# A change to a kernel

A Trainium2 kernel in raw Bass. Each change is traced through the code before it is run; then its result is given, and at the end why.

## The inputs

From the reference program:

~~~python
D_MODEL = 1024
BATCH = 1
SEQ = 512
DEPTH = 1
D_MIX = 2 * D_MODEL
D_CONV = D_MIX // 2
D_LRU = D_MIX - D_CONV
CONV_GROUPS = 8
LRU_HEADS = 8
LRU_HEAD_DIM = D_LRU // LRU_HEADS
CONV_KERNEL = 31
SHORT_CONV = 4
LRU_C = 8.0
D_IN = 3 * D_CONV + 2 * D_LRU
EPS = 1e-6
N_META = 16
GRID_W = 64
Q_BLOCK = 128
ROPE_THETA = 10000.0
MLA_HEADS = 4
Q_LORA = 256
KV_LORA = 128
NOPE_DIM = 128
ROPE_DIM = 64
V_DIM = 128
QK_DIM = NOPE_DIM + ROPE_DIM
GQA_HEADS = 4
GQA_KV_HEADS = 2
GQA_DIM = 128
AXIAL_HALF = GQA_DIM // 2
MLA_WIDTH = MLA_HEADS * V_DIM
GQA_WIDTH = GQA_HEADS * GQA_DIM
MIX_WIDTH = MLA_WIDTH + GQA_WIDTH
IN_SPLITS = (Q_LORA, KV_LORA, ROPE_DIM, GQA_HEADS * GQA_DIM, GQA_KV_HEADS * GQA_DIM, GQA_KV_HEADS * GQA_DIM)
IN_COLS = sum(IN_SPLITS)
IN_OFFSETS = tuple(int(o) for o in np.cumsum(IN_SPLITS)[:-1])
N_EXPERTS = 32
TOP_K = 4
D_FF = D_MODEL
SWIGLU_LIMIT = 7.0
SWIGLU_ALPHA = 1.702
RMS_EPS = 1e-6
LN_EPS = 1e-5
DEEPNORM_ALPHA = (2.0 * DEPTH) ** 0.25
def setup_inputs(seed=0):
    out = dict(first_inputs(seed))
    for name, value in second_inputs(seed + 1).items():
        if name != "x":
            out[name + "_2"] = value
    return out
def setup_inputs(seed=0):
    import zlib
    import numpy as np
    out = dict(_drawn_inputs(seed))
    spreads = {}
    factors = {'dw_b': 4.444,
     'cln_b': 6.888,
     'pw2_b': 3.803,
     'br': 8.0,
     'bi': 4.67,
     'g_q_a_2': 4.67,
     'g_q_gqa_2': 5.606,
     'g_k_gqa_2': 5.089,
     'b_router_2': 3.538,
     'b_gate_up_2': 8.0,
     'b_down_2': 6.41,
     'ln2_b_2': 2.853}
    for name, (base, spread) in spreads.items():
        noise = np.random.default_rng([zlib.crc32(name.encode()), seed]).standard_normal(out[name].shape)
        drawn = base * np.exp(spread * noise) if base else spread * noise
        out[name] = __import__('jax').numpy.asarray(drawn.astype(out[name].dtype))
    for name, factor in factors.items():
        out[name] = (out[name] * factor).astype(out[name].dtype)
    return out
~~~

## The kernel

This version passes the check below. Parts that the changes do not touch are left out, as marked.

~~~python
from contextlib import ExitStack
import math
import concourse.bass as bass
from concourse import mybir
F32 = mybir.dt.float32
F32R = mybir.dt.float32r
I32 = mybir.dt.int32
U32 = mybir.dt.uint32
ALU = mybir.AluOpType
ACT = mybir.ActivationFunctionType
AX = mybir.AxisListType
P = 128
D = 1024
KD = D // P
# ... lines 15 to 26 left out
HM = 4
NOPE, ROPE = 128, 64
# ... lines 29 to 35 left out
for _name, _n in (("c", 8), ("norm_g", 8), ("mod_b", 16), ("cln_g", 8), ("cln_b", 8), ("pw2_b", 8), ("sc_b", 8),
                  ("br", 8), ("bi", 8), ("lam", 8), ("dw_b", 8), ("sc_w", 8 * STAPS), ("dw_w", 8 * TAPS),
# ... lines 38 to 54 left out
PLAIN = (0, 3, 4, 5, 6)
PARTED = [n for n in range(N_IN) if n not in PLAIN]
N_INR = len(PARTED)
N_SPLIT = N_INR + N_PW2 + N_OUT + N_IN2
# ... lines 59 to 87 left out
    def link(self, ins):
        self.go(ins)
        self.wait()
def program(nc, a, out, h1_dram, y_dram):
    slot_rows = nc.dram_tensor("slot_rows", (P * BLOCKS, 2), F32, kind="Internal").ap()
    slot_blocks = slot_rows.rearrange("(p b) w -> p b w", b=BLOCKS)
    with ExitStack() as ctx:
        sems = {}
        def sig(name):
            if name not in sems:
                sems[name] = ctx.enter_context(nc.semaphore(name))
            return sems[name]
# ... lines 100 to 109 left out
        aTs = sb("aTs", [P, 2, KD, P], F32R)
# ... lines 111 to 126 left out
        def ch(name, k=0, n=1):
            o = CHAN[name][0] + k
            return chan[:, o:o + n]
# ... lines 130 to 146 left out
        hT = m1.take(KD, T)
# ... lines 148 to 178 left out
        hT_hi, hT_low = halves(flat[0]) + halves(flat[1]), halves(hT_rest) + [bgu[:, q * T:(q + 1) * T] for q in range(4)]
# ... lines 180 to 183 left out
        scs_hi = hT_hi
# ... lines 185 to 286 left out
        c_act, c_sig, lam_abs, lam_e, lam_neg = (col(n, 8) for n in ("c_act", "c_sig", "lam_abs", "lam_e", "lam_neg"))
        rate, nrate, lam_z, shift, gain = (col(n, 8) for n in ("rate", "nrate", "lam_z", "shift", "gain"))
# ... lines 289 to 323 left out
        def split_count(s):
            return N_INR + s + 1
        def ring_tile(s):
            if s >= -1:
                return T_PW2 + s
            return T_IN + PARTED[s + N_INR]
        def last_use(n):
            if n < T_GATE and n - T_IN in PLAIN:
                return sig("u_ready"), 2 * (n - T_IN) + 2
            if n < T_GATE:
                return sig("w_lo"), PARTED.index(n - T_IN) + 1
# ... lines 335 to 384 left out
        def split_free(eng, s):
            n = s - N_PW2 - N_OUT
            if s - 2 < -N_INR:
# ... lines 388 to 396 left out
        def split_done(eng, s):
            if s < 0:
                eng.wait_ge(sig("u_ready"), 2 * PARTED[s + N_INR] + 2)
# ... lines 400 to 423 left out
        def _(sp):
            sp.dma_start(chan[:], a["chan"]).then_inc(sig("chan_in"), 16)
            for k in range(KD):
                sp.dma_start(hT[:, k, :], a["xT"][k * P:(k + 1) * P, :]).then_inc(sig("xT_in") if k < KD // 2 else xT_rest, 16)
# ... lines 428 to 482 left out
                    sp.wait_ge(*last_use(max(n for n in range(N_PHASE1) if n % RING1 == j)))
                elif j == RING1:
                    sp.wait_ge(sig("o_used"), TC + 2)
                elif j >= SLOTS:
                    sp.wait_ge(sig("lo_ready"), LEAD + (j - SLOTS + 1))
                expert_tile(j, 0)
            sp.wait_ge(sig("list_ready"), 4)
            n_items = sp.value_load(nint[0:1, 0:1], min_val=E, max_val=E + 16)
            with sp.Fori(1, n_items) as i:
                e = sp.value_load(eint[0:1, bass.ds(i, 1)], min_val=0, max_val=E - 1)
                for j in range(EXPERT_TILES):
                    before = (i - 1) if j < SLOTS else i
                    wait_alone(sp, sig("lo_ready"), sp.to_reg(before * PAIRS + (LEAD + (j - SLOTS) % EXPERT_TILES + 1)))
                    expert_tile(j, e)
            wait_alone(sp, sig("lo_ready"), n_items * PAIRS)
            sp.wait_ge(sig("rows_added"), 1)
            for t in range(TC):
                sp.dma_start(ybuf[t], y_dram[t * P:(t + 1) * P, :]).then_inc(sig(f"side{t}_in"), 16)
            for t in range(TC - 1):
                sp.wait_ge(sig("out_ready"), t + 1)
                sp.dma_start(out[t * P:(t + 1) * P, :], ybuf[t]).then_inc(sig("out_written"), 16)
            for q in range(2):
                sp.wait_ge(sig("ln2_vec"), TC + 1 + q)
                sp.dma_start(out[T - P:T, q * 512:(q + 1) * 512], ybuf[TC - 1][:, q * 512:(q + 1) * 512]).then_inc(sig("out_written"), 16)
            sp.wait_ge(sig("out_written"), 16 * (TC + 1))
        @block.gpsimd
        def _(pool):
            nc.gpsimd.memset(crep[:, 0, :], 1.0 / D).then_inc(sig("crep"), 1)
            nc.gpsimd.memset(v[:, :, 0:TAPS - 1], 0.0).then_inc(sig("pads_zero"), 1)
# ... lines 512 to 518 stand in the diff
            for q in range(19, 0, -2):
                pst.link(G.tensor_tensor(se, se, zz, ALU.mult))
                pst.link(G.tensor_scalar(se, se, 1.0 / q, None, ALU.add))
            pst.link(G.tensor_tensor(se, se, z_, ALU.mult))
            pst.link(G.tensor_scalar(zz, lam_neg, 0.0, 8.0, ALU.max, ALU.mult))
            pst.link(G.tensor_scalar(se, se, 16.0, None, ALU.mult))
# ... lines 525 to 531 stand in the diff
            pool.wait_ge(sig("mod_used"), MOD_DONE[-1])
            pool.dma_start(gates_w[:, 0:KD, :], a["wr"].rearrange("h d e -> d h e")).then_inc(sig("gates_in"), 16)
            pool.dma_start(gates_w[:, KD:, :], a["wi"].rearrange("h d e -> d h e")).then_inc(sig("gates_in"), 16)
            pool.wait_ge(sig("slots_made"), 2)
            pool.dma_start(slot_blocks, fill).then_inc(sig("slots_stored"), 16)
            pool.dma_start(slot_s, fill[:, 0, :]).then_inc(sig("slot_s_in"), 16)
            for j in range(KD):
                for q in range(1, FIRST_TAPS[j]):
                    at = ADDED[j] + q - 1
                    pool.wait_ge(sig("tap_made"), MADE[j] + q + 1)
                    if at > 0:
                        pool.wait_ge(sig("tap_added"), at)
                    G.tensor_tensor(vc[:, j, :], vc[:, j, :], tap_out[:, at % 4, :], ALU.add).then_inc(sig("tap_added"), 1)
            pool.wait_ge(sig("slots_stored"), 16)
            pool.wait_ge(sig("u_taken"), N_IN)
            pool.dma_start(gate1[:], a["rows"][:, ROWS["gate_b"]:ROWS["gate_b"] + D].partition_broadcast(P)).then_inc(sig("gateb_in"), 16)
            pool.dma_start(x2[:], a["x"].rearrange("(t p) d -> p t d", p=P)).then_inc(sig("xtok_in"), 16)
            pool.wait_ge(sig("pw2_ready"), 2 * N_PW2)
            pool.dma_start(rows1.rearrange("p a b -> p (a b)"),
                           a["rows"][:, ROWS["final_g"]:ROWS["final_g"] + 3 * D].partition_broadcast(P)).then_inc(sig("rows1_in"), 16)
            pool.dma_start(h[0:META, TC, :], a["meta_tokens_2"][:, :]).then_inc(sig("meta_in"), 16)
            def load_rows(dst, name, n, signal):
                pool.dma_start(dst, a["rows"][:, ROWS[name]:ROWS[name] + n].partition_broadcast(P)).then_inc(signal, 16)
            pool.wait_ge(sig("h_ready"), LC)
            pool.dma_start(tab[:, 0:TC, :], a["tab"][0:T, :].rearrange("(t p) n -> p t n", p=P)).then_inc(sig("tab_in"), 16)
            pool.dma_start(tab[0:META, TC, :], a["tab"][T:L, :]).then_inc(sig("tab_in"), 16)
            load_rows(qk_rows[:], "g_qk", 2 * P + E, sig("rows2_in"))
            pool.wait_ge(sig("o_taken"), 8 * TC)
            pool.dma_start(wrouter, a["w_router_2"].rearrange("(k p) e -> p k e", p=P)).then_inc(sig("router_in"), 16)
            load_rows(ln_rows[:, 0, :], "ln1_g", D, sig("ln_rows_in"))
# ... lines 562 to 658 left out
        def _(pe):
# ... lines 660 to 871 left out
            def first_products(part):
                w = first_tile.rearrange("p (k n) -> p k n", k=KD)
                for half in range(2):
                    for k in range(4 * part, 4 * part + 4):
                        if half == 0:
                            pe.wait_ge(sig("hT"), k + 1)
                        i = mm(ps[:, half, :], w[:, k, half * P:(half + 1) * P], hT[:, k, :], start=(k == 0), stop=(k == KD - 1))
# ... lines 879 to 883 left out
            mod_columns(1)
            first_products(1)
            def split_tile(s):
                pe.wait_ge(sig("w_hi"), split_count(s))
                pe.wait_ge(sig("w_lo"), split_count(s))
                return split_parts(s)
            THREE = ((0, 0), (1, 0), (0, 1))
            def gate_rows(n):
                if n == 0:
                    pe.wait_ge(sig("crep"), KD + 1)
                wait_tile(pe, T_GATE + n)
                w = tile(T_GATE + n).rearrange("p (k n) -> p k n", k=2)
                for kk in range(2):
                    k = 2 * n + kk
                    for half in range(2):
                        i = mm(ps[:, 6 + half, :], crep[:, k, :], w[:, kk, half * 512:(half + 1) * 512],
                               start=(k == 0), stop=(k == KD - 1))
                i.then_inc(sig("gate_used"), 1)
            for n in range(1, N_IN):
                if n >= 2:
                    pe.wait_ge(sig("u_taken"), n - 1)
                dst = [ps[:, 2 * (n % 2) + half, :] for half in range(2)]
                if n in PLAIN:
                    wait_tile(pe, T_IN + n)
                    w = tile(T_IN + n).rearrange("p (k n) -> p k n", k=KD)
                    for half in range(2):
                        for k in range(KD):
                            i = mm(dst[half], w[:, k, half * P:(half + 1) * P], hT[:, k, :], start=(k == 0), stop=(k == KD - 1))
                        i.then_inc(sig("u_ready"), 1)
                else:
                    w = [x.rearrange("p (k n) -> p k n", k=KD) for x in split_tile(PARTED.index(n) - N_INR)]
                    for half in range(2):
                        for k in range(KD):
                            for w_ in range(2):
                                mm(dst[half], w[w_][:, k, half * P:(half + 1) * P], hT_hi[k], start=(k == 0 and w_ == 0), stop=False)
                    for half in range(2):
                        for k in range(KD):
                            if n == PARTED[0] and half == 0:
                                pe.wait_ge(sig("hT_low"), k + 1)
                            i = mm(dst[half], w[0][:, k, half * P:(half + 1) * P], hT_low[k], start=False, stop=(k == KD - 1))
                        i.then_inc(sig("u_ready"), 1)
                if 9 <= n <= 16:
                    lru_gates(pe, n - 9)
                if n == 18:
                    channel_mean(pe)
                    for g in range(N_GATE):
                        if g == 3:
                            channel_var(pe)
                        gate_rows(g)
            pe.wait_ge(sig("u_taken"), N_IN - 1)
            for n in range(N_PW2):
                if n == 1:
                    pe.wait_ge(sig("u_taken"), N_IN)
                w = [x.rearrange("p (k n) -> p k n", k=KD) for x in split_tile(n)]
                for half in range(2):
                    m = 2 * n + half
                    if m >= 4:
                        pe.wait_ge(sig("yconv"), m - 3)
                    for k in range(KD):
                        if m == 0:
                            pe.wait_ge(sig("v_pass"), 3 * KD + k + 1)
                        for w_, x_ in THREE:
                            i = mm(ps[:, m % 4, :], w[w_][:, k, half * P:(half + 1) * P], (vc_hi, vc_lo)[x_][k],
                                   start=(k == 0 and (w_, x_) == (0, 0)), stop=(k == KD - 1 and (w_, x_) == (0, 1)))
                    i.then_inc(sig("pw2_ready"), 1)
            pe.wait_ge(sig("gate1"), 2)
# ... lines 950 to 1132 left out
            pe.wait_ge(sig("o_taken"), 8 * TC - 1)
            for t in range(TC - 1):
                mixed(0, t)
            turn_o(TC - 1)
            pe.wait_ge(sig("o_taken"), 8 * TC)
            mixed(1, 0)
            mixed(0, 3).then_inc(sig("o_used"), 1)
            mixed(2, 0)
            mixed(1, 1)
            mixed(3, 0).then_inc(sig("o_used"), 1)
            mixed(2, 1)
            mixed(3, 1).then_inc(sig("o_used"), 1)
            mixed(1, 2)
            turn_h1(0)
            mixed(2, 2)
            logits(0)
            mixed(3, 2).then_inc(sig("o_used"), 1)
            mixed(1, 3)
            mixed(2, 3).then_inc(sig("o_used"), 1)
            mixed(3, 3).then_inc(sig("o_used"), 1)
            turn_h1(1)
            turn_h1(2)
            logits(1)
            logits(2)
            turn_h1(3)
            logits(3)
            experts(pe)
        @block.scalar
        def _(act):
            A = nc.scalar.activation
# ... lines 1163 to 1169 stand in the diff
                act.wait_ge(sig("xT_in") if k < KD // 2 else xT_rest, 16 * (KD // 2))
                if k >= 2:
                    act.wait_ge(sig("xsq_summed"), k - 1)
                A(rep[:, k % 2, :], hT[:, k, :], ACT.Square).then_inc(sig("xsq"), 1)
            act.wait_ge(sig("xsq_summed"), KD)
            act.wait_ge(sig("const_in"), 16)
            st.link(A(rep[:, 0, :], ps[:, 4, :], ACT.Ln, bias=cst("eps6")))
            A(rep[:, 1, :], rep[:, 0, :], ACT.Exp, scale=-0.5).then_inc(sig("rstd"), 1)
            def lru_act(j):
                r, ig, s, al = (lru[:, q, :] for q in range(4))
                b = 4 + 2 * (j % 2)
                act.wait_ge(sig("gates_ps"), j + 1)
                if j == 0:
                    act.wait_ge(sig("rate"), 1)
                if j >= 1:
                    act.wait_ge(sig("ylru"), j)
                A(r, ps[:, b, :], ACT.Sigmoid, bias=ch("br", j)).then_inc(sig("gates_taken"), 1)
                A(ig, ps[:, b + 1, :], ACT.Sigmoid, bias=ch("bi", j)).then_inc(sig("gates_taken"), 1)
                act.wait_ge(sig("gates_taken"), 2 * j + 2)
                st.go(A(s, r, ACT.Tanh, scale=rate[:, j:j + 1]))
                nc.scalar.preload_act_table_set("natural_log_exp_and_others")
                A(al, r, ACT.Exp, scale=nrate[:, j:j + 1]).then_inc(sig("a_ready"), 1)
                st.wait()
                act.wait_ge(sig("a_ready"), j + 1)
                st.link(A(r, s, ACT.Ln, bias=cst("tiny")))
                A(s, s, ACT.Ln, bias=ONE).then_inc(sig("logs"), 1)
                act.wait_ge(sig("logd"), j + 1)
                A(r, r, ACT.Exp, scale=0.5, bias=cst("hln2")).then_inc(sig("mult"), 1)
            def gate_sig(n):
                b = 2 * (n % 2)
                act.wait_ge(sig("u_ready"), 2 * n + 2)
                if n >= 2:
                    act.wait_ge(sig("u_taken"), n - 1)
                A(sgt[:, n % 2, :], ps[:, b + 1, :], ACT.Sigmoid).then_inc(sig("u_sig"), 1)
                if n >= 16:
                    if n < 18:
                        act.wait_ge(sig("ylru"), n - 9)
                    A(lsil[:, n % 2, :], ps[:, b, :], ACT.Sigmoid).then_inc(sig("u_sig2"), 1)
            def weights_high(s):
                wait_tile(act, ring_tile(s))
                split_free(act, s)
                if s - 2 >= -N_INR:
                    act.wait_ge(sig("w_lo"), split_count(s - 2))
                c_ = slice(0, split_wide(s))
                A(split_parts(s)[0][:, c_], tile(ring_tile(s))[:, c_], ACT.Copy).then_inc(sig("w_hi"), 1)
            def short_start(j):
                if j >= 2:
                    act.wait_ge(sig("xs"), j - 1)
                st.link(A(lxb[:, j % 2, STAPS - 1:], ps[:, 2 * (j % 2), :], ACT.Copy))
                if j >= 2:
# ... lines 1220 to 1230 stand in the diff
                    short_start(n - 8)
                if 5 <= n < KD:
                    weights_high(n + 2 - N_IN)
                if n < KD:
                    for q in range(FIRST_TAPS[n]):
                        src, w = v[:, n, q:q + T], ch("dw_w", n * TAPS + q)
                        if q == 0:
                            act.wait_ge(sig("u_taken"), n + 1)
                            A(vc[:, n, :], src, ACT.Identity, scale=w, bias=ch("dw_b", n)).then_inc(sig("tap_made"), 1)
                        else:
                            at = ADDED[n] + q - 1
                            if at >= 4:
                                act.wait_ge(sig("tap_added"), at - 3)
                            A(tap_out[:, at % 4, :], src, ACT.Copy, scale=w).then_inc(sig("tap_made"), 1)
                if 8 <= n < 17:
                    weights_high(n + 2 - N_IN)
                if 9 <= n <= 16:
                    lru_act(n - 9)
            for k in range(4, KD):
                act.wait_ge(sig("ylru"), KD)
                A(ylru_hi[k], ylru[:, k, :], ACT.Copy).then_inc(sig("parts_hi"), 1)
            gate_sig(18)
            for k in range(KD):
                act.wait_ge(sig("v_pass"), k + 1)
                A(v_tmp[:, k, :], vc[:, k, :], ACT.Square).then_inc(sig("v_act"), 1)
            weights_high(-1)
            weights_high(0)
            act.wait_ge(sig("vsq_summed"), 1)
            nc.scalar.preload_act_table_set("natural_log_exp_and_others")
            st.link(A(rep[:, 0, :], ps[:, 5, :], ACT.Ln, bias=cst("eps6")))
            A(rep[:, 1, :], rep[:, 0, :], ACT.Exp, scale=-0.5).then_inc(sig("rstd"), 1)
            for k in range(KD):
                act.wait_ge(sig("v_pass"), KD + k + 1)
                A(v_tmp[:, k, :], vc[:, k, :], ACT.Sigmoid, bias=ch("cln_b", k)).then_inc(sig("v_act"), 1)
            for k in range(KD):
                act.wait_ge(sig("v_pass"), 2 * KD + k + 1)
                A(vc_hi[k], vc[:, k, :], ACT.Copy).then_inc(sig("v_act"), 1)
            gate_sig(N_IN - 1)
            weights_high(1)
            for n in range(N_PW2):
                for m in (2 * n, 2 * n + 1):
# ... lines 1272 to 1274 left out
                    A(scs_hi[m], scs[:, m, :], ACT.Copy).then_inc(sig("parts_hi"), 1)
                weights_high(n + 2)
            split_done(act, N_PW2 - 1)
            for k in range(4):
                A(ylru_hi[k], ylru[:, k, :], ACT.Copy).then_inc(sig("parts_hi"), 1)
            for s in range(N_PW2 + 2, N_PW2 + N_OUT):
                weights_high(s)
# ... lines 1282 to 1286 left out
            def h_rstd(i):
# ... lines 1288 to 1291 left out
                A(emb_rstd[0:r, t:t + 1], emb_ln[0:r, t:t + 1], ACT.Exp, scale=-0.5).then_inc(sig("emb_rstd"), 1)
            def h_out(i):
                t = ORDER[i]
                for q in range(2):
                    act.wait_ge(sig("hT2_ps"), max(2 * i + q + 1, 2))
                    A(hz[t][:, 0, 4 * q:4 * q + 4, :], turned_h(i, q), ACT.Copy).then_inc(sig("hT2"), 1)
            def z_out(unit):
# ... lines 1299 to 1302 left out
                A(z[0:r, t, :], ps[0:r, Z_BANK[unit], 0:wd], ACT.Copy).then_inc(sig("z"), 1)
            def z_rstd(unit):
                g, t = Z_UNITS[unit]
                c_ = slice(9 * t + (0, 3, 7)[g], 9 * t + (3, 7, 9)[g])
                act.wait_ge(sig("z_ss"), unit + 1)
                st.link(A(z_ln[:, c_], z_ss[:, c_], ACT.Ln, scale=1.0 / P, bias=cst("eps6")))
                A(z_ss[:, c_], z_ln[:, c_], ACT.Exp, scale=-0.5).then_inc(sig("z_rstd"), 1)
            def a_out(o):
# ... lines 1311 to 1314 left out
                if t < TC:
                    for k in range(2):
                        st.go(A(qanT[:, k, tk], ps[:, 0, k * P:(k + 1) * P], ACT.Copy, scale=ch("g_q_a", k)))
                st.link(A(kvanT[:, tk], ps[:, 0, 2 * P:2 * P + r], ACT.Copy, scale=ch("g_kv_a")))
                A(krT[:, tk], ps[:, 0, 3 * P:3 * P + r], ACT.Copy).then_inc(sig("turned"), 1)
            def b_out(t):
                act.wait_ge(sig("turned_ps"), AT_B + t + 1)
                A(qgT[:, :, t * P:(t + 1) * P], ps[:, 1, :].rearrange("p (h n) -> p h n", h=4), ACT.Copy).then_inc(sig("turned"), 1)
            def c_out(t):
                r = rows_of(t)
                act.wait_ge(sig("turned_ps"), AT_C + t + 1)
                A(kgT[:, :, t * P:t * P + r], ps[:, 2 + t % 2, 0:256].rearrange("p (h n) -> p h n", h=2)[:, :, 0:r], ACT.Copy).then_inc(sig("turned"), 1)
# ... lines 1327 to 1329 left out
            weights_high(W_Z)
# ... lines 1331 to 1335 left out
            weights_high(W_Z + 1)
# ... lines 1337 to 1347 left out
            weights_high(W_Z + 2)
            z_out(3)
            weights_high(W_Z + 3)
            z_out(4)
            weights_high(W_Z + 4)
# ... lines 1353 to 1366 left out
            weights_high(W_Z + 5)
# ... lines 1368 to 1382 left out
            for j in range(HM):
                act.wait_ge(sig("qkn_ps"), j + 1)
                A(qnT[:, j, :], ps[:, BANK_QN[j], :], ACT.Copy).then_inc(sig("qkn"), 1)
            def values_out(t):
                r = rows_of(t)
                act.wait_ge(sig("vm_ps"), t + 1)
                A(vm[0:r, t, :], ps[0:r, BANK_QN[t] if t < TC else 2, :], ACT.Copy).then_inc(sig("vm"), 1)
            for t in range(LC):
                c_out(t)
                if t < HM:
                    act.wait_ge(sig("qkn_ps"), HM + t + 1)
                    A(knT[:, t, 0:T], ps[:, BANK_QN[t], :], ACT.Copy).then_inc(sig("qkn"), 1)
# ... lines 1395 to 1397 left out
            A(knT[:, :, T:L], ps[:, 3, 0:HM * META].rearrange("p (h n) -> p h n", h=HM), ACT.Copy).then_inc(sig("qkn"), 1)
            values_out(TC)
            for t in range(TC):
                act.wait_ge(sig("qpT_ps"), t + 1)
                for first, part in qpT[t]:
                    A(part, rope_ps(t, first, part), ACT.Copy).then_inc(sig("qkn"), 1)
            def probs(u):
                hh, qt = UNITS[u]
                scale = (NOPE + ROPE) ** -0.5 if hh < HM else P ** -0.5
# ... lines 1407 to 1409 left out
                A(pr[:, u % 2, :].rearrange("p (a b) -> p a b", a=2), ps[:, 2 * (u % 2):2 * (u % 2) + 2, 0:HALF], ACT.Exp,
                  bias=nmaxs[:, u:u + 1], scale=scale, accum_out=psums[:, u:u + 1]).then_inc(sig("prob"), 1)
            def turned(u):
# ... lines 1413 to 1415 left out
                A(pT[:, u % 2, 0:T], ps[:, 4, :], ACT.Copy).then_inc(sig("probT"), 1)
                A(pT[0:META, u % 2, T:LC * P], ps[0:META, 5, 0:P], ACT.Copy).then_inc(sig("probT"), 1)
            def mix_high(i):
# ... lines 1419 to 1425 left out
                A(dst[:, kk * 512:(kk + 1) * 512], tile(T_O + n)[:, kk * 512:(kk + 1) * 512], ACT.Copy,
                  scale=ch("g_o", 4 * (n // 2) + kk)).then_inc(sig("w_hi"), 1)
            def o_scale(t):
# ... lines 1429 to 1431 left out
                c_ = slice(2 * t, 2 * t + 2)
                st.link(A(o_ln[:, c_], o_ss[:, c_], ACT.Ln, scale=1.0 / 512, bias=cst("eps6")))
                A(o_rstd[:, c_], o_ln[:, c_], ACT.Exp, scale=-0.5).then_inc(sig("o_rstd"), 1)
            def oT_high(t):
                act.wait_ge(sig("oT_ps"), t + 1)
                for q in range(2):
                    A(oT[t][:, 0, 4 * q:4 * q + 4, :], ps[:, TURN_BANK[t] + q, :].rearrange("p (k n) -> p k n", k=4), ACT.Copy).then_inc(sig("oT"), 1)
            def h1_rstd(t):
                act.wait_ge(sig("ln_var"), t + 1)
                st.link(A(ln_ln[:, t:t + 1], bn_mv[:, t, 1:2], ACT.Ln, bias=cst("eps5")))
                A(ln_rstd[:, t:t + 1], ln_ln[:, t:t + 1], ACT.Exp, scale=-0.5).then_inc(sig("ln_rstd"), 1)
            def h1_out(t):
                act.wait_ge(sig("h1T_ps"), t + 1)
                for q in range(2):
                    A(h1T[:, t % 2, 4 * q:4 * q + 4, :], ps[:, OUT_BANK[t] + q, :].rearrange("p (k n) -> p k n", k=4), ACT.Copy).then_inc(sig("h1T"), 1)
# ... lines 1447 to 1466 left out
            A(bgu[:], bgu_raw, ACT.Copy).then_inc(sig("bgu_hi"), 1)
            act.wait_ge(sig("bias_in"), 48)
            A(bdown, bdown_raw, ACT.Copy).then_inc(sig("bgu_hi"), 1)
# ... lines 1470 to 1476 left out
            def gate_exp(t):
                act.wait_ge(sig("best"), t + 1)
                A(gates[:, t, :], v8[:, t, 0:TOPK], ACT.Exp, bias=nv0[:, t:t + 1], accum_out=gsum[:, t:t + 1]).then_inc(sig("gate_exp"), 1)
# ... lines 1480 to 1486 left out
            A(gT, ps[:, 5, :], ACT.Copy).then_inc(sig("gT"), 1)
            def high(x, q, bank, signal):
                A(x[:, 0, 4 * q:4 * q + 4, :], ps[:, bank, :].rearrange("p (k n) -> p k n", k=4), ACT.Copy).then_inc(signal, 1)
# ... lines 1490 to 1494 left out
            def output(n):
# ... lines 1496 to 1498 left out
                A(ysb, ps[:, 4:6, :].rearrange("p a b -> p (a b)"), ACT.Copy, scale=gate_s[:]).then_inc(sig("y_ready"), 1)
            with act.Fori(0, n_items) as i:
                def split_high(lo, hi):
                    for c in range(lo, hi):
# ... lines 1503 to 1508 left out
                        A(split[:, 0, c % SPLITS, :], chunk(c), ACT.Copy).then_inc(sig("hi_ready"), 1)
                def sigmoid(half):
                    act.wait_ge(sig("lo_used"), i * PAIRS + (4 * (half + 1) + SPLITS // 2))
                    gu = ps[:, 2 * half:2 * half + 2, :].rearrange("p b (n o) -> p (b n) o", o=2)
                    A(glu[:, half, :], gu[:, :, 0], ACT.Relu, scale=-1.0, bias=top).then_inc(sig("glu_ready"), 1)
                    act.wait_ge(sig("glu_ready"), i * 2 + (half + 1))
                    A(gsig[:, half, :], glu[:, half, :], ACT.Sigmoid, scale=-SWALPHA, bias=sig_top).then_inc(sig("gsig_ready"), 1)
# ... lines 1516 to 1518 left out
                sigmoid(0)
                split_high(12, 16)
                act.wait_ge(sig("at_ps"), i * 2 + 1)
                high(aTs, 0, 6, sig("at_hi"))
                split_high(16, 19)
                sigmoid(1)
                split_high(19, 22)
                act.wait_ge(sig("at_ps"), i * 2 + 2)
                high(aTs, 1, 6, sig("at_hi"))
                for q in range(2):
                    act.wait_ge(sig("xt_ps"), i * 2 + 3 + q)
                    high(xTs, q, 7 - 6 * q, sig("xt_hi"))
                split_high(22, 24)
            act.wait_ge(sig("acc"), 2 * TC)
            act.wait_ge(sig("lo_used"), n_items * PAIRS + SPLITS // 2)
            act.wait_ge(sig("slot_s_in"), n_items * 16 + 16)
            A(y_last[0], ps[:, 4:6, :].rearrange("p a b -> p (a b)"), ACT.Copy, scale=gate_s[:]).then_inc(sig("y_ready"), 1)
            nc.scalar.preload_act_table_set("natural_log_exp_and_others")
            def last_rstd(t):
                act.wait_ge(sig("ln_var"), TC + t + 1)
                st.link(A(ln_ln[:, t:t + 1], bn_mv[:, t, 1:2], ACT.Ln, bias=cst("eps5")))
                A(ln_rstd[:, t:t + 1], ln_ln[:, t:t + 1], ACT.Exp, scale=-0.5).then_inc(sig("ln_rstd"), 1)
            for t in range(TC - 1):
                last_rstd(t)
                act.wait_ge(sig("ln2_vec"), t + 1)
                act.wait_ge(sig("ln_rstd"), TC + t + 1)
                A(ybuf[t], ybuf[t], ACT.Copy, scale=ln_rstd[:, t:t + 1]).then_inc(sig("ln2_normed"), 1)
            last_rstd(TC - 1)
        @block.vector
        def _(dve):
# ... lines 1549 to 1558 stand in the diff
                if i > 0:
                    dve.wait_ge(sig("mod_used"), MOD_DONE[i - 1])
                for kk in range(2):
                    k = 2 * (i % 4) + kk
                    src = mod_tile(i)[:, kk * D:(kk + 1) * D]
                    if k == 0:
                        st.link(V.tensor_scalar(mod_acc[:, c0:c0 + D], src, c_act[:, k:k + 1], None, ALU.mult))
                    elif k < KD - 1:
                        j = V.scalar_tensor_tensor(mod_acc[:, c0:c0 + D], src, c_act[:, k:k + 1], mod_acc[:, c0:c0 + D], ALU.mult, ALU.add)
                        if kk == 1:
                            j.then_inc(sig("mod_used"), 1)
                        else:
                            st.link(j)
                    else:
                        for q in range(4):
                            c_ = slice(c0 + q * 256, c0 + (q + 1) * 256)
                            V.scalar_tensor_tensor(mod_acc[:, c_], src[:, q * 256:(q + 1) * 256], c_act[:, k:k + 1], mod_acc[:, c_],
                                                   ALU.mult, ALU.add).then_inc(sig("mod_used"), 1)
# ... lines 1577 to 1590 stand in the diff
                    V.tensor_tensor(hT_low[k], hT[:, k, :], hT_hi[k], ALU.subtract).then_inc(sig("hT_low"), 1)
            mod_sum(0)
# ... lines 1593 to 1614 stand in the diff
                q = next_tap[j]
                next_tap[j] += 1
                src = v[:, j, q:q + T]
                w = ch("dw_w", j * TAPS + q)
                acc = ps[:, 4 + j % 4, :] if in_bank[j] else vc[:, j, :]
                in_bank[j] = bank and (q < TAPS - 1 or j in MERGED)
                dst = ps[:, 4 + j % 4, :] if in_bank[j] else vc[:, j, :]
                if q == FIRST_TAPS[j] and j in MERGED:
                    dve.wait_ge(sig("u_taken"), j + 1)
                    i = V.tensor_scalar(dst, src, w, None, ALU.mult)
                else:
                    if q == FIRST_TAPS[j]:
                        dve.wait_ge(sig("tap_added"), ADDED[j + 1])
                    else:
                        dve.wait_ge(sig("dve_step"), tap_done[j])
                    i = V.scalar_tensor_tensor(dst, src, w, acc, ALU.mult, ALU.add)
                if q == TAPS - 1 and j in MERGED:
                    st.link(i)
                    dve.wait_ge(sig("tap_added"), ADDED[j + 1])
                    i = V.tensor_tensor(vc[:, j, :], dst, vc[:, j, :], ALU.add)
                if q == TAPS - 1:
                    i.then_inc(sig("conv"), 1)
                else:
                    st.go(i)
                tap_done[j] = st.n
                last_j[0] = j
            def conv_taps(count, n=KD + 1, bank=False):
                for _ in range(count):
                    two = [j for j in range(KD) if next_tap[j] < TAPS and (j < n or j == n and j in MERGED)][:2]
                    if not two:
                        return
                    one_tap(two[1] if len(two) == 2 and two[0] == last_j[0] else two[0], bank)
            def weights_low(s):
                dve.wait_ge(sig("w_hi"), split_count(s))
                split_free(dve, s)
                c_ = slice(0, split_wide(s))
                hi, lo = split_parts(s)
                V.tensor_tensor(lo[:, c_], tile(ring_tile(s))[:, c_], hi[:, c_], ALU.subtract).then_inc(sig("w_lo"), 1)
            def lru_vec(j):
                r, ig, s, al = (lru[:, q, :] for q in range(4))
                dve.wait_ge(sig("logs"), j + 1)
                V.tensor_tensor(r, r, s, ALU.subtract).then_inc(sig("logd"), 1)
                st.link(V.tensor_tensor(ig, ig, xs[:, j % 2, :], ALU.mult))
                dve.wait_ge(sig("mult"), j + 1)
                dve.wait_ge(sig("a_ready"), j + 1)
                st.link(V.tensor_tensor(ig, ig, r, ALU.mult))
                V.tensor_tensor_scan(s, al, ig, 0.0, ALU.mult, ALU.add).then_inc(sig("scan"), 1)
                dve.wait_ge(sig("scan"), j + 1)
                if j == 4:
# ... lines 1664 to 1671 stand in the diff
            V.memset(fill[:, :, 1], 0.0).then_inc(sig("slots_made"), 1)
            for n in range(N_IN):
                b = 2 * (n % 2)
                if n < 16:
                    dve.wait_ge(sig("u_ready"), 2 * n + 2)
                    dve.wait_ge(sig("u_sig"), n + 1)
                if n < KD:
                    V.tensor_tensor(v[:, n, TAPS - 1:], ps[:, b, :], sgt[:, n % 2, :], ALU.mult).then_inc(sig("u_taken"), 1)
                    if n >= 5:
                        weights_low(n + 2 - N_IN)
                    conv_taps((13, 14, 14, 18, 18, 14, 14, 12)[n], n, n < KD - 1)
                elif n < 16:
                    j = n - 8
                    dve.wait_ge(sig("xs_begun"), j + 1)
                    if j >= 2:
                        dve.wait_ge(sig("ylru"), j - 1)
                    V.tensor_tensor(lsil[:, j % 2, :], ps[:, b + 1, :], sgt[:, n % 2, :], ALU.mult).then_inc(sig("u_taken"), 1)
                    x_ = xs[:, j % 2, :]
                    at = 0
                    for q in range(1, STAPS):
                        if q >= 2:
                            conv_taps(1)
                            dve.wait_ge(sig("dve_step"), at)
                        i = V.scalar_tensor_tensor(x_, lxb[:, j % 2, q:q + T], ch("sc_w", j * STAPS + q), x_, ALU.mult, ALU.add)
                        if q < STAPS - 1:
                            st.go(i)
                            at = st.n
                    i.then_inc(sig("xs"), 1)
                    weights_low(n + 2 - N_IN)
                    conv_taps(2)
# ... lines 1702 to 1704 left out
                else:
                    c = 2 * (n - 16)
                    if n == 16:
                        weights_low(n + 2 - N_IN)
# ... lines 1709 to 1712 left out
                    if n == 19:
# ... lines 1714 to 1716 left out
                        weights_low(-1)
                        weights_low(0)
                        dve.wait_ge(sig("rstd"), 2)
                        for k in range(KD):
                            V.scalar_tensor_tensor(vc[:, k, :], vc[:, k, :], ch("cln_g", k), rep[:, 1, :], ALU.mult, ALU.mult).then_inc(sig("v_pass"), 1)
                        for k in range(KD):
                            dve.wait_ge(sig("v_act"), KD + k + 1)
                            V.scalar_tensor_tensor(vc[:, k, :], vc[:, k, :], ch("cln_b", k), v_tmp[:, k, :], ALU.add, ALU.mult).then_inc(sig("v_pass"), 1)
# ... lines 1725 to 1733 left out
            weights_low(1)
# ... lines 1735 to 1742 left out
            for n in range(N_PW2):
                for m in (2 * n, 2 * n + 1):
                    dve.wait_ge(sig("pw2_ready"), m + 1)
                    V.scalar_tensor_tensor(scs[:, m, :], ps[:, m % 4, :], ch("pw2_b", m), scs[:, m, :], ALU.add, ALU.mult).then_inc(sig("yconv"), 1)
# ... lines 1747 to 1749 left out
                weights_low(n + 2)
# ... lines 1751 to 1753 left out
            for s in range(N_PW2 + 2, N_PW2 + 6):
                weights_low(s)
            dve.wait_ge(sig("xtok_in"), 16)
            dve.wait_ge(sig("gate1"), 2)
            def add_y(half, t):
                c_ = slice(half * 512, (half + 1) * 512)
                tmp = rep[:, t % 2, :]
                st.link(V.tensor_tensor(tmp, ps[:, 4 * half + t, :], gate1[:, c_], ALU.mult))
                V.tensor_tensor(x2[:, t, c_], x2[:, t, c_], tmp, ALU.add).then_inc(sig("x2"), 1)
# ... lines 1763 to 1765 left out
            for s in range(N_PW2 + 6, N_PW2 + N_OUT):
                weights_low(s)
# ... lines 1768 to 1805 left out
            weights_low(W_Z)
# ... lines 1807 to 1811 left out
            weights_low(W_Z + 1)
# ... lines 1813 to 1883 left out
            weights_low(W_Z + 2)
            z_sums(3)
            weights_low(W_Z + 3)
            z_sums(4)
            weights_low(W_Z + 4)
# ... lines 1889 to 1956 left out
            weights_low(W_Z + 5)
# ... lines 1958 to 1987 left out
            def nmax(u):
                hh, qt = UNITS[u]
                scale = (NOPE + ROPE) ** -0.5 if hh < HM else P ** -0.5
                dve.wait_ge(sig("scores_ps"), u + 1)
                st.link(V.tensor_reduce(nmaxs[:, u:u + 1], ps[:, 2 * (u % 2):2 * (u % 2) + 2, 0:HALF], AX.XY, ALU.max))
                V.tensor_scalar(nmaxs[:, u:u + 1], nmaxs[:, u:u + 1], -scale, None, ALU.mult).then_inc(sig("nmax"), 1)
# ... lines 1994 to 1999 left out
            def mix_low(i):
                n, kk = i // 4, i % 4
                dve.wait_ge(sig("w_hi"), N_SPLIT + i + 1)
                c_ = slice(kk * 512, (kk + 1) * 512)
# ... lines 2004 to 2006 left out
                V.scalar_tensor_tensor(lo[:, c_], tile(T_O + n)[:, c_], ch("g_o", 4 * (n // 2) + kk), hi[:, c_], ALU.mult, ALU.subtract).then_inc(sig("w_lo"), 1)
# ... lines 2008 to 2040 left out
            def h1_norm(t):
                dve.wait_ge(sig("o_used"), (2, 3, 4, 6)[t])
                for half in range(2):
                    c_ = slice(half * 512, (half + 1) * 512)
                    st.go(V.scalar_tensor_tensor(h1[:, t, c_], h[:, t, c_], ALPHA, ps[:, OUT_BANK[t] + half, :], ALU.mult, ALU.add))
# ... lines 2046 to 2234 left out
            for q in range(2):
                c_ = slice(q * 512, (q + 1) * 512)
                V.scalar_tensor_tensor(x[:, c_], x[:, c_], ln_rstd[:, TC - 1:TC], ln_rows[:, 1, c_], ALU.mult, ALU.add).then_inc(sig("ln2_vec"), 1)
# ... lines 2238 to 2273 left out
def kernel(**inputs):
# ... lines 2275 to 2279 left out
    per_channel = {"c": x["c"][0], "norm_g": x["norm_g"][0], "mod_b": x["mod_b"][0][:2 * D], "lam": x["lam"][0]}
# ... lines 2281 to 2311 left out
~~~

## The check

Each version is built for the chip and then run in the instruction-level simulator with its race detector on. The run must end, and the outputs must be finite and agree with the reference within bounds. A version can fail by a data race, a semaphore race, a deadlock, NaN or inf, wrong values, a read of memory that it has not written, or a refusal by the build. The simulator fills memory that was never written with NaN and refuses most reads of bytes that still belong to an earlier tile.

## Change 1, to the kernel above

~~~diff
--- before.py
+++ after.py
@@ -512,7 +512,7 @@
             nc.gpsimd.memset(lxb[:, :, 0:STAPS - 1], 0.0).then_inc(sig("pads_zero"), 1)
             pst = Steps(pool, sig("pool_step"))
             G = nc.gpsimd
-            pool.wait_ge(sig("c_act"), 3)
+            pool.wait_ge(sig("vectors"), 3)
             z_, zz, se = lam_z, rate, nrate
             pst.link(G.tensor_tensor(zz, z_, z_, ALU.mult))
             pst.link(G.memset(se, 1.0 / 21))
@@ -525,7 +525,7 @@
             pst.link(G.tensor_tensor(zz, zz, se, ALU.add))
             G.tensor_scalar(se, zz, -1.0, None, ALU.mult).then_inc(sig("rate"), 1)
             pool.wait_ge(sig("const_in"), 16)
-            pool.wait_ge(sig("c_act"), 1)
+            pool.wait_ge(sig("vectors"), 1)
             pool.wait_ge(sig("xsq_summed"), KD)
             for k in range(KD):
                 G.tensor_scalar(crep[:, k, :], cst("ones"), c_act[:, k:k + 1], None, ALU.mult).then_inc(sig("crep"), 1)
@@ -1163,7 +1163,7 @@
             st = Steps(act, sig("act_step"))
             act.wait_ge(sig("chan_in"), 16)
             A(c_sig, ch("c", 0, 8), ACT.Sigmoid).then_inc(sig("c_sig"), 1)
-            act.wait_ge(sig("c_act"), 2)
+            act.wait_ge(sig("vectors"), 2)
             nc.scalar.preload_act_table_set("natural_log_exp_and_others")
             A(lam_e, lam_abs, ACT.Exp, scale=-1.0).then_inc(sig("c_sig"), 1)
             for k in range(KD):
@@ -1220,11 +1220,14 @@
                     act.wait_ge(sig("ylru"), j - 1)
                 A(xs[:, j % 2, :], lxb[:, j % 2, 0:T], ACT.Identity, scale=ch("sc_w", j * STAPS), bias=ch("sc_b", j)).then_inc(sig("xs_begun"), 1)
             act.wait_ge(sig("pads_zero"), 2)
-            for k in range(KD):
-                act.wait_ge(sig("hT"), k + 1)
-                A(hT_hi[k], hT[:, k, :], ACT.Copy).then_inc(sig("hT_hi"), 1)
-            weights_high(-N_INR)
-            weights_high(-N_INR + 1)
+            for g in range(2):
+                act.wait_ge(sig("vectors"), 4 + g)
+                for k in range(4 * g, 4 * g + 4):
+                    A(hT[:, k, :], hT[:, k, :], ACT.Identity, scale=gain[:, k:k + 1], bias=shift[:, k:k + 1]).then_inc(sig("hT"), 1)
+                for k in range(4 * g, 4 * g + 4):
+                    act.wait_ge(sig("hT"), k + 1)
+                    A(hT_hi[k], hT[:, k, :], ACT.Copy).then_inc(sig("hT_hi"), 1)
+                weights_high(-N_INR + g)
             for n in range(18):
                 gate_sig(n)
                 if 8 <= n < 16:
@@ -1549,10 +1552,10 @@
             V = nc.vector
             st = Steps(dve, sig("dve_step"))
             dve.wait_ge(sig("c_sig"), 1)
-            V.tensor_tensor(c_act, ch("c", 0, 8), c_sig, ALU.mult).then_inc(sig("c_act"), 1)
+            V.tensor_tensor(c_act, ch("c", 0, 8), c_sig, ALU.mult).then_inc(sig("vectors"), 1)
             st.link(V.tensor_scalar(lam_neg, ch("lam", 0, 8), -1.0, None, ALU.mult))
-            V.tensor_tensor(lam_abs, ch("lam", 0, 8), lam_neg, ALU.max).then_inc(sig("c_act"), 1)
-            dve.wait_ge(sig("c_act"), 1)
+            V.tensor_tensor(lam_abs, ch("lam", 0, 8), lam_neg, ALU.max).then_inc(sig("vectors"), 1)
+            dve.wait_ge(sig("vectors"), 1)
             def mod_sum(i):
                 g, c0 = i // 4, i // 4 * D
                 dve.wait_ge(sig(f"side{i % 4}_in"), 32 * (i // 4 + 1))
@@ -1577,14 +1580,12 @@
             def scaled(lo, hi):
                 for k in range(lo, hi):
                     st.go(V.tensor_tensor(hT[:, k, :], hT[:, k, :], rep[:, 1, :], ALU.mult))
-            def modulated(g):
+            def channel_gain(g):
                 c_ = slice(4 * g, 4 * g + 4)
                 dve.wait_ge(sig("mod_cols"), g + 1)
                 st.go(V.tensor_tensor(shift[:, c_], ps[:, 5 + g, 0:4], ch("mod_b", 4 * g, 4), ALU.add))
                 st.link(V.tensor_tensor(gain[:, c_], ps[:, 5 + g, 4:8], ch("mod_b", 8 + 4 * g, 4), ALU.add))
-                st.link(V.scalar_tensor_tensor(gain[:, c_], gain[:, c_], 1.0, ch("norm_g", 4 * g, 4), ALU.add, ALU.mult))
-                for k in range(4 * g, 4 * g + 4):
-                    V.tensor_scalar(hT[:, k, :], hT[:, k, :], gain[:, k:k + 1], shift[:, k:k + 1], ALU.mult, ALU.add).then_inc(sig("hT"), 1)
+                V.scalar_tensor_tensor(gain[:, c_], gain[:, c_], 1.0, ch("norm_g", 4 * g, 4), ALU.add, ALU.mult).then_inc(sig("vectors"), 1)
             def rest_of(lo, hi):
                 for k in range(lo, hi):
                     dve.wait_ge(sig("hT_hi"), k + 1)
@@ -1593,22 +1594,21 @@
             dve.wait_ge(sig("c_sig"), 2)
             st.link(V.tensor_scalar(lam_z, lam_e, 2.0, None, ALU.add))
             st.link(V.reciprocal(rate, lam_z))
-            V.tensor_tensor(lam_z, rate, lam_e, ALU.mult).then_inc(sig("c_act"), 1)
+            V.tensor_tensor(lam_z, rate, lam_e, ALU.mult).then_inc(sig("vectors"), 1)
             mod_sum(1)
             mod_sum(2)
+            mod_sum(3)
             dve.wait_ge(sig("rstd"), 1)
             scaled(0, 4)
-            mod_sum(3)
             dve.wait_ge(sig("chan_in"), 16)
-            modulated(0)
+            channel_gain(0)
+            mod_sum(4)
             scaled(4, KD)
-            mod_sum(4)
-            rest_of(0, 2)
             mod_sum(5)
-            rest_of(2, 4)
             mod_sum(6)
             mod_sum(7)
-            modulated(1)
+            rest_of(0, 1)
+            channel_gain(1)
             next_tap, tap_done, in_bank = list(FIRST_TAPS), [0] * KD, [False] * KD
             last_j = [-1]
             def one_tap(j, bank):
@@ -1664,8 +1664,9 @@
                     dve.wait_ge(sig("tap_added"), ADDED[KD])
                 V.tensor_tensor(ylru[:, j, :], s, lsil[:, j % 2, :], ALU.mult).then_inc(sig("ylru"), 1)
             dve.wait_ge(sig("pads_zero"), 2)
+            rest_of(1, 4)
+            weights_low(-N_INR)
             rest_of(4, KD)
-            weights_low(-N_INR)
             weights_low(-N_INR + 1)
             V.tensor_scalar(fill_i[:, :, 0], cst("tok", TC - 1, TC).to_broadcast([P, BLOCKS]), float(P), None,
                             ALU.add).then_inc(sig("slots_made"), 1)
~~~

### Trace

1. Hunks in order.
- Pool: waits `c_act` 3 and 1 become `vectors` 3 and 1; they guard lam_z and c_act reads.
- ACT start: wait `c_act` 2 becomes `vectors` 2, guarding lam_abs.
- ACT split block: the scale-and-shift of hT moves here as `Identity` with pointer scale and bias, in two groups of four chunks. Each group waits `vectors` 4+g, increments `hT`, makes its hT_hi copies, then issues `weights_high(-N_INR + g)`.
- DVE start: increments and the wait are renamed.
- `modulated` becomes `channel_gain`: gain and shift from PSUM banks 5 and 6, last op increments `vectors`, hT work removed.
- DVE order: mod_sum(3) moves before scaled(0,4), mod_sum(4) before scaled(4,KD), and only rest_of(0,1) stays early.
- DVE later: rest_of(1,4), weights_low(-N_INR), rest_of(4,KD), weights_low(-N_INR+1).

2. Does `vectors` mix increments? All five come from DVE: 1 for c_act, 2 for lam_abs, 3 for lam_z, 4 for gain group 0, 5 for gain group 1. Waits are Pool 3 and 1, ACT 2, 4 and 5, DVE 1. The value never drops and each of the thresholds 1 to 3 names the same op as before. Between increments stand `st.link` waits (lam_neg, the two lam_z steps, the gain add). The counter has one producer and its thresholds match.

3. Is the moved Identity legal, and is its input finished? `scale=gain[:, k:k+1], bias=shift[:, k:k+1]` are [128,1] pointers, and the Trainium skill's ScalarE page gives func(scale*in + bias) with such operands, so the value is gain*x+shift as before. Identity with pointer scale and bias is already used for vc, and no PSUM operand enters.
Inputs for g=0: scaled(0,4) are four `st.go`, then shift by `st.go`, then gain by `st.link`. The link waits for DVE steps issued so far before the op that raises `vectors` to 4, as its name and `self.go(ins); self.wait()` show. So hT[0..3] and shift have landed. For g=1, scaled(4,KD) precedes the link in channel_gain(1), and `vectors` 5 follows it. Closed by the `st.link` on the gain add.

4. Are ACT's own hT writes visible to its copies? Copy k waits `hT` >= k+1, with increments only from the Identities in queue order: 1..4 in g=0, 5..8 in g=1. PE `first_products` waits `hT` k+1 too, and the DVE subtract waits `hT_hi` k+1, raised only after copy k, itself after Identity k. hT has its waits in each reader.

5. Can the reordering deadlock? DVE reaches `vectors` 4 after mod_sum(0..3), rstd and mod_cols 1. ACT then raises hT 1..4 and hT_hi 1..4 before weights_high(-N_INR). DVE goes through mod_sum(4), scaled, mod_sum(5..7), then rest_of(0,1), needing hT_hi 1, already due. channel_gain(1) needs mod_cols 2 from PE, whose mod_columns(1) needs mod sums, and whose first group needs hT 1..4. After `vectors` 5, ACT raises hT 5..8 and hT_hi 5..8. DVE weights_low(-N_INR) needs w_hi 1, raised in ACT's group 0. No circle appears in printed lines. The body of `split_free` for the first two splits and the loader waits are left out.

6. Does the earlier weights_high(-N_INR) overwrite anything live? It now runs while mod_sum(4..7) may still be reading. The home of `split_parts` and the branch under `if s - 2 < -N_INR:` are left out, so nothing is claimed.

7. What did the old position of weights_high(-N_INR) guard? The PE reads hT_hi in the loop for partitioned tiles:
`mm(dst[half], w[w_][:, k, half * P:(half + 1) * P], hT_hi[k], ...)`
There is no wait on `hT_hi` there. PLAIN is (0, 3, 4, 5, 6), so PARTED[0] = 1 and n=1 is the first such trip. Its waits come from split_tile(-N_INR): split_count(-N_INR) = 1, so `w_hi` >= 1 and `w_lo` >= 1. The `u_taken` wait applies only for n >= 2, and the `hT_low` waits stand in the second loop, after the hi products.
Before the change, w_hi 1 came from an ACT op queued after all eight hT_hi copies, and w_lo 1 from a DVE op after rest_of(4,KD), which waited `hT_hi` 8. Either covered hT_hi[0..7].

8. Same trip after the change. ACT order: Identities 0..3, copies 0..3, weights_high(-N_INR) giving w_hi 1, wait `vectors` 5, Identities 4..7, copies 4..7, weights_high(-N_INR+1) giving w_hi 2. DVE order: rest_of(1,4) waiting `hT_hi` up to 4, weights_low(-N_INR) giving w_lo 1, then rest_of(4,KD). So w_hi 1 and w_lo 1 together imply only hT_hi[0..3].

9. Could an earlier PE wait cover chunks 4..7? first_products(1) waits `hT` 5..8. Those are Identity increments, and ACT issues all of those Identities before copy 4. PE can therefore pass `hT` 8, finish tile 0, pass w_hi 1 and w_lo 1, and start n=1, half 0, k=4 reading hT_hi[4] with no edge from copy 4. The same holds for k=5, 6, 7. The few lines left out before `mod_columns(1)` are the tail of first_products and what leads up to its second group; for a wait there to help it would have to imply hT_hi 8, and none is printed. The architecture page of the Trainium skill says engines run in parallel and order only through semaphores, so nothing joins ACT's copies to the PE reads.

10. Later trips: n=2 waits w_hi 2, which ACT issues after copies 4..7, so its hi reads are covered. hT_low reads at n=1 wait `hT_low` k+1, each after hT_hi k+1, but those waits follow the unguarded reads. Only the hi products of n=1 are exposed.

11. Weighing: the semaphore merge, the operand forms and the wait graph hold where printed. The fault is the lost cover on hT_hi[4..7] at tile 1, an ACT write against a PE read in SBUF with no ordering. It is a missing edge on every schedule, though the bytes could happen to be ready; a race detector would be expected to report it before any value comparison. The forecast is a data race.

Verdict before the run: it fails with a data race (chance of passing: 7 in 100).

### Result

The version failed with a data race.

~~~text
RaceCondition: Single-core race (core 0)
READ(aTs) without proper synchronization with prior op WRITE(aTs) which is Activation instruction #26, but this READ is only synchronized with Activation instructions through #25.
Prior Instruction I-4592 : ACT Activation wait:S[hT]>=5 out=[dt.float32r@aTs_set:[[2048, 128], [1, 512]]] in=[dt.float32@arena_set+2048:[[29760, 128], [1, 512]], 0, 1, 0] func=ActivationFunctionType.Copy  update:S[hT_hi]++1
Current Instruction I-946 :  PE Matmult out=[dt.float32@ps_set+1024:[[4096, 128], [1, 512]]] in=[dt.float32r@aTs_set:[[2048, 128], [1, 512]], dt.float32r@split_set+3072:[[8192, 128], [1, 128]]] start_tensor_calc=False stop_tensor_calc=False tile_size=(128, 128) tile_position=(0, 0) 
~~~

## Trying a fix

Step 9 found this fault. The WRITE is copy 4, waiting `hT` >= 5 and raising `hT_hi`; the READ is a Matmult at n=1. Its cover, #25, fits Identity 7, just before copy 4, #26. PE needs a direct `hT_hi` wait per chunk, keeping the early weight split.

~~~diff
--- before.py
+++ after.py
@@ -915,4 +915,6 @@
                     for half in range(2):
                         for k in range(KD):
+                            if n == PARTED[0] and half == 0:
+                                pe.wait_ge(sig("hT_hi"), k + 1)
                             for w_ in range(2):
                                 mm(dst[half], w[w_][:, k, half * P:(half + 1) * P], hT_hi[k], start=(k == 0 and w_ == 0), stop=False)
~~~

Before chunk k is read at n=1, half 0, PE waits for copy k; queue order carries the cover to half 1 and later tiles. `hT_hi` has eight increments, all from ACT, so the waits up to 8 can be met. ACT needs only `vectors` 5 and its own `hT` counts to reach copies 4..7, and no printed wait makes those depend on tile 1. The remaining risk is a hidden fault around the earlier `weights_high(-N_INR)`, whose `split_free` body is left out. Chance of passing: 90 in 100.

The patched version passed the check.

The run confirms that the `hT_hi` waits cure the race, and shows no hidden fault; the patched version was not run on a chip. One word of the forecast is false: ACT does not need "only `vectors` 5 and its own `hT` counts", since `wait_tile(act, ring_tile(s))` in `weights_high(-N_INR)` comes first. The patch gives up no part of the change. Putting `weights_low(-N_INR)` back after `rest_of(4, KD)` would also order the reads, but would make them wait for subtracts whose results they do not read.

## Why change 1 failed

In the passing kernel all eight copies preceded the first `weights_high`, and `rest_of(4, KD)` preceded `weights_low(-N_INR)`, so either count that `split_tile` waits for covered every chunk. The rule is the architecture page's: engines run in parallel and synchronize only through semaphores. On a chip the matmul could read old bytes of hT_hi[4] to [7]; not run.

The trace in hindsight. The forecast before the first run was right, and steps 7 to 9 decided it. Step 6 rested on the left-out bodies of `split_parts` and `split_free`, and step 5 on unseen loader waits; the patched version's pass shows no race or deadlock there in the simulator. Step 9's doubt about the left-out lines before `mod_columns(1)` is settled too: no wait there protected the read.

To carry over. When a producer's loop is split into groups and a later signal is raised after the first group, list every reader that relied on that signal, or on one chained to it, to cover the whole loop, and check which chunks it still covers.
